# A change to a kernel

A Trainium2 kernel in raw Bass. Each change is traced through the code before it is run; then its result is given, and at the end why.

## The inputs

From the reference program:

~~~python
D_MODEL = 1024
BATCH = 1
SEQ = 256
DEPTH = 2
HEAD_DIM = 64
RET_HEADS = 4
RET_DK = 64
RET_DV = 128
DIL_HEADS = 4
SB_HEADS = 4
MIX_WIDTH = RET_HEADS * RET_DV + DIL_HEADS * HEAD_DIM + SB_HEADS * HEAD_DIM
IN_SIZES = (RET_HEADS * RET_DK, RET_HEADS * RET_DK, RET_HEADS * RET_DV, RET_HEADS * RET_DV,
            DIL_HEADS * HEAD_DIM, DIL_HEADS * HEAD_DIM, DIL_HEADS * HEAD_DIM,
            SB_HEADS * HEAD_DIM, SB_HEADS * HEAD_DIM, SB_HEADS * HEAD_DIM)
IN_WIDTH = sum(IN_SIZES)
D_FF = 2816
BLOCK = 128
RET_CHUNK = 128
WINDOWS = (128, 512, 2048)
DILATIONS = (1, 4, 16)
ROPE_THETA = 10000.0
ALPHA = (2.0 * DEPTH) ** 0.25
BETA = (8.0 * DEPTH) ** -0.25
LN_EPS = 1e-5
GN_EPS = 1e-6
FFN_RES = 0.5
N_MOD = 9
GRID_W = 64
CTX_LEN = 256
N_Q_HEADS = 8
N_KV_HEADS = 2
ATTN_WIDTH = N_Q_HEADS * HEAD_DIM
KV_WIDTH = N_KV_HEADS * HEAD_DIM
Q_BLOCK = 128
POOL_WINDOWS = (2, 4, 8, 16)
N_POOL_GROUPS = 4
POOL_GROUP_DIM = 128
CONV_WIDTH = D_MODEL
CONV_K = 3
def setup_inputs(seed=0):
    out = dict(first_inputs(seed))
    for name, value in second_inputs(seed + 1).items():
        if name != "x":
            out[name + "_2"] = value
    return out
def setup_inputs(seed=0):
    import zlib
    import numpy as np
    out = dict(_drawn_inputs(seed))
    spreads = {}
    factors = {'b_ada': 5.326,
     'ctx_2': 8.0,
     'c_ctx_2': 5.193,
     'b_mod_2': 8.0,
     'q_norm_g_2': 8.0,
     'k_norm_g_2': 8.0,
     'pool_scale_2': 8.0}
    for name, (base, spread) in spreads.items():
        noise = np.random.default_rng([zlib.crc32(name.encode()), seed]).standard_normal(out[name].shape)
        drawn = base * np.exp(spread * noise) if base else spread * noise
        out[name] = __import__('jax').numpy.asarray(drawn.astype(out[name].dtype))
    for name, factor in factors.items():
        out[name] = (out[name] * factor).astype(out[name].dtype)
    return out
~~~

## The kernel

This version passes the check below. Parts that the changes do not touch are left out, as marked.

~~~python
from contextlib import ExitStack
import numpy as np
import concourse.bass as bass
from concourse import mybir
F32 = mybir.dt.float32
R32 = mybir.dt.float32r
ALU = mybir.AluOpType
ACT = mybir.ActivationFunctionType
AX_X = mybir.AxisListType.X
P = 128
S = 256
TT = S // P
# ... lines 13 to 107 left out
def build(nc, A, out):
    with ExitStack() as ctx:
# ... lines 110 to 169 left out
        psum = ctx.enter_context(nc.psum_tensor("psum", [P, 8, 512], F32))
# ... lines 171 to 290 left out
        m_pe = steps("mixer_pe", "p30 p31 p40 p41 p50 qk2 p51 qk3 p00 qk4 qk5 A0 p01 A1 B0 p10 C0 A2 B1 p11 C1 A3 B2 p20 C2 "
                     "qk0 qk1 B3 A4 C3 A5 C4 C5 p21 out".split())
        m_act = steps("mixer_act", "ev30 ev31 ev40 ev41 ev50 qk2 ev51 ev00 qk4 exp0 ev01 ln1 PT0 ev10 exp2 a1 ev11 PT2 ln3 "
                      "ev20 qk0 a3 gn_sqrt ev21 silu_g".split())
        m_dve = steps("mixer_dve", "rot1 qk3 qk5 max0 p0 na1 rot0 lk1 max2 s1 y0 am1 p2 y1 na3 lk3 y2 qk1 s3 r4 am3 r5 y3 "
                      "gn_var y".split())
# ... lines 297 to 323 left out
        before = {}
# ... lines 325 to 334 left out
        def expert_landed(layer, s, e, first):
            return e * 32 + (slot_landed(f"moe{layer}", s) - (32 if KC - SPARE <= s < KC and not first else 0))
        block = ctx.enter_context(nc.Block())
        @block.sync
        def _(sp):
            def mod_bias_row(job, first=False):
                if not first:
# ... lines 342 to 399 left out
            for l in range(LAYERS):
                ffn_stream(l, 0)
                def mix_chunks(first, end):
                    for n in range(first, end):
# ... lines 404 to 521 left out
        def _(pool):
# ... lines 523 to 553 left out
            def set_cond(job, first=False):
                if not first:
# ... lines 556 to 603 left out
        def _(pe):
            ident = K["ident"]
            def keep_running(bank, n):
                for _ in range(n):
                    pe.matmul(psum[:, bank, 0:256], ident[:, :], K["ones"][:, :].unsqueeze(1).to_broadcast([P, 2, P]),
                              start=True, stop=True, skip_group_check=True)
            def mod_quarter(job, done, c, bank=6, first=None):
                if c == 0:
                    if first is None:
                        pe.wait_ge(mod_taken, job)
                    pe.wait_ge(cond_set, done + 1)
                if first is None:
# ... lines 616 to 618 left out
                w = W_mod[:, c % 2, :] if first is None else first_mod[4 * job + c]
# ... lines 620 to 648 left out
            def turn_tiles(first, waits=None):
                for t in range(TT):
                    if waits:
                        keep_running(0 if t else 7, waits[t])
                    turn_tile(first + t, t)
                if waits:
                    keep_running(0, waits[2])
# ... lines 656 to 716 left out
            def mixer(l):
# ... lines 718 to 731 left out
                def row_sum(n):
                    mod_sum(l * JOBS_LAYER + (FIRST_JOBS + PAIRS + n), MIX_BANK[n], mix_acc[n])
                def heads_turned(g, bank):
                    kind, hb = g // 2, g % 2
                    for n, col in enumerate((QCOL[kind], KCOL[kind])):
                        for t in range(TT):
                            ins = pe.transpose(psum[:, bank, S * n + P * t:S * n + P * t + P],
                                               proj[:, t, col + P * hb:col + P * hb + P], ident[:, :])
                    ins.then_inc(m_pe.sig(f"qk{g}"), 1)
                def scores(b):
                    kind, hb = ATT[b]
                    for hh in range(2):
                        q, k_ = qm[:, NH * kind + 2 * hb + hh, :], kT[:, 2 * kind + hb, :]
                        bk = psum[:, 4 + 2 * (b % 2) + hh, :]
                        if kind == DIL:
                            pe.matmul(bk[:, 0:P], q[:, 0:P], k_[:, 0:P], start=True, stop=True)
                            ins = pe.matmul(bk[:, P:3 * P], q[:, P:S], k_[:, :], start=True, stop=True)
                        else:
                            pe.matmul(bk[:, 0:S], k_[:, 0:P], q[:, :], start=True, stop=True)
                            ins = pe.matmul(bk[:, S:3 * P], k_[:, P:S], q[:, P:S], start=True, stop=True)
                    ins.then_inc(m_pe.sig(f"A{b}"), 1)
                def second(b):
                    kind, hb = ATT[b]
                    bk = psum[:, 4 + 2 * (b % 2):6 + 2 * (b % 2), :]
                    if kind == DIL:
                        pe.wait_ge(m_dve.s, m_dve.at(f"p{b}", l))
                        for hh in range(2):
                            for c in range(3):
                                ins = pe.transpose(bk[:, hh, P * c:P * c + P], att[b % 2][:, hh, P * c:P * c + P], ident[:, :])
                    else:
                        pe.wait_ge(m_dve.s, m_dve.at(f"lk{b}", l))
                        for hh in range(2):
                            lk = stb_z[:, hh, :]
                            pe.matmul(bk[:, hh, 0:3 * P], K["later"][:, :], lk, start=True, stop=False, skip_group_check=True)
                            ins = pe.matmul(bk[:, hh, P:S], K["ones"][:, :], lk[:, S:3 * P], start=False, stop=True,
                                            skip_group_check=True)
                    ins.then_inc(m_pe.sig(f"B{b}"), 1)
                def values(b):
                    kind, hb = ATT[b]
                    if kind == DIL:
                        pe.wait_ge(m_act.s, m_act.at(f"PT{b}", l))
                    elif kind == STB:
                        pe.wait_ge(m_dve.s, m_dve.at(f"am{b}", l))
                    else:
                        pe.wait_ge(m_dve.s, m_dve.at(f"r{b}", l))
                    for hh in range(2):
                        h, w = 2 * hb + hh, VW[kind]
                        pT = dil_pT[:, hh, :] if kind == DIL else att[b % 2][:, hh, :]
                        v = proj[:, :, VCOL[kind] + w * h:VCOL[kind] + w * h + w]
                        if kind == RET:
                            o = [psum[:, t, w * h:w * h + w] for t in range(TT)]
                        else:
                            o = [psum[:, 1 + kind, S * t + w * h:S * t + w * h + w] for t in range(TT)]
                        pe.matmul(o[0], pT[:, 0:P], v[:, 0, :], start=True, stop=True)
                        pe.matmul(o[1], pT[:, P:S], v[:, 0, :], start=True, stop=False)
                        ins = pe.matmul(o[1], pT[:, S:3 * P], v[:, 1, :], start=False, stop=True)
                    ins.then_inc(m_pe.sig(f"C{b}"), 1)
                project(3, 0, 4)
                project(3, 1, 5)
                project(4, 0, 6)
                row_sum(0)
                project(4, 1, 7)
                pe.wait_ge(m_act.s, m_act.at("ev30", l))
                project(5, 0, 4)
                row_sum(1)
                pe.wait_ge(m_act.s, m_act.at("ev40", l))
                pe.wait_ge(m_dve.s, m_dve.at("rot1", l))
                heads_turned(2, 6)
                pe.wait_ge(m_act.s, m_act.at("ev31", l))
                project(5, 1, 5)
                pe.wait_ge(m_act.s, m_act.at("ev41", l))
                heads_turned(3, 7)
                project(0, 0, 0)
                row_sum(2)
                pe.wait_ge(m_act.s, m_act.at("ev51", l))
                heads_turned(4, 6)
                pe.wait_ge(m_dve.s, m_dve.at("qk3", l))
                heads_turned(5, 7)
                scores(0)
                project(0, 1, 1)
# ... lines 812 to 817 stand in the diff
                values(0)
                scores(2)
                second(1)
                pe.wait_ge(m_act.s, m_act.at("ev01", l))
                project(1, 1, 1)
                pe.wait_ge(mod_taken, l * JOBS_LAYER + (FIRST_JOBS + 2 * PAIRS - 2))
                values(1)
                scores(3)
                second(2)
                pe.wait_ge(m_act.s, m_act.at("ev10", l))
                project(2, 0, 0)
                pe.wait_ge(m_dve.s, m_dve.at("y0", l))
                values(2)
                pe.wait_ge(m_dve.s, m_dve.at("rot0", l))
                heads_turned(0, 4)
                heads_turned(1, 5)
                pe.wait_ge(m_act.s, m_act.at("ev11", l))
                row_sum(3)
                second(3)
                pe.wait_ge(m_act.s, m_act.at("qk0", l))
# ... lines 838 to 843 stand in the diff
                pe.wait_ge(mod_taken, l * JOBS_LAYER + (FIRST_JOBS + 2 * PAIRS - 1))
                values(4)
                values(5)
                project(2, 1, 4)
                keep_running(7, 8)
                turn(y_tok, lambda t: (m_dve.s, m_dve.at("y", l)))
                turned(l * 4 + 2)
                times_rows(uT, lambda u: slot(MIX_IN_USES + u), lambda: row_sum(4)).then_inc(m_pe.sig("out"), 1)
            for job in range(FIRST_JOBS):
                for c in range(4):
                    if 4 * job + c == 6:
                        pe.wait_ge(s_const, 16 * (len(CONSTS) - len(MIXER_ONLY)))
                        turn_tiles(1)
                        keep_running(3, 9)
                    if 4 * job + c == 7:
                        keep_running(3, 2)
                    mod_quarter(job, job, c, bank=job, first=job)
            for job in range(FIRST_JOBS):
                pe.wait_ge(mod_taken, job + 1)
                for h in range(2):
                    ins = pe.matmul(psum[:, 2, 8 * job + h:8 * job + 8:2], first_row[job][:, P * h:P * h + P], ident[:, 0:97:32],
                                    start=True, stop=True)
            ins.then_inc(pe_cols, 1)
            keep_running(3, 12)
            for l in range(LAYERS):
                if l:
                    turn_tiles(6 * l + 1, (15, 8, 5))
                turned(l * 4)
                ffn(l, 0)
                turn_tiles(6 * l + 3, (11, 8, 3))
                turned(l * 4 + 1)
                mixer(l)
                turn_tiles(6 * l + 5, (0, 11, 5))
                turned(l * 4 + 3)
                ffn(l, 1)
            turn(ctx_tok, lambda t: (s_ctx, 16))
            pe.wait_ge(tr_act, 10)
            def in_slot(phase, s):
                pe.wait_ge(landed[s], slot_landed(phase, s))
                return s
            for t in range(TT):
                turn_tile(13 + t, t)
                s = in_slot("in", MIXIN_S[2]) if t == 0 else MIXIN_S[2]
                if t == 0:
                    pe.wait_ge(pn_var, 11)
                for kc in range(KC):
                    ins = pe.matmul(psum[:, t, 0:256], ctx_uT[:, kc, P * t:P * t + P], part(W[:, s, :], 0, KC, 256)[:, kc, :],
                                    start=(kc == 0), stop=(kc == KC - 1))
                ins.then_inc(m2_pe.sig(f"c{t}"), 1)
            turned(9)
            for t, b in ((0, 0), (0, 1), (1, 0), (1, 1), (0, 2), (1, 2)):
                if t == 0 and b < 2:
                    pe.wait_ge(m2_act.s, m2_act.at(f"c{b}"))
                for n, g in enumerate(((0, 1), (2,), (3, 4))[b]):
                    s = in_slot("in", MIXIN_S[g]) if t == 0 else MIXIN_S[g]
                    for kc in range(KC):
                        ins = pe.matmul(psum[:, 3 * t + b, 256 * n:256 * n + 256], uT[:, kc, P * t:P * t + P],
                                        part(W[:, s, :], 0, KC, 256)[:, kc, :], start=(kc == 0), stop=(kc == KC - 1))
                ins.then_inc(m2_pe.sig(f"p{t}{b}"), 1)
            pe.wait_ge(m2_act.s, m2_act.at("p12"))
            pe.wait_ge(m2_dve.s, m2_dve.at("rope"))
            for n, src in enumerate((ctx_kv[:, 0, 0:P], ctx_kv[:, 1, 0:P], proj2[:, 0, 512:640], proj2[:, 1, 512:640])):
                ins = pe.transpose(psum[:, 4, P * n:P * n + P], src, ident[:, :])
            ins.then_inc(m2_pe.sig("kT"), 1)
            for j in range(4):
                for t in range(TT):
                    c = S * (j % 2) + P * t
                    ins = pe.transpose(psum[:, 5 + j // 2, c:c + P], proj2[:, t, P * j:P * j + P], ident[:, :])
            ins.then_inc(m2_pe.sig("q"), 1)
            pe.wait_ge(s_const2, 16 * len(CONSTS2))
            for i in range(2):
                for g in (2 * i, 2 * i + 1):
                    for t in range(TT):
                        ins = pe.matmul(psum[:, 2 + i, S * (g % 2):S * (g % 2) + S], proj2[:, t, 768 + P * g:768 + P * g + P],
                                        pool_c[:, g, t, :], start=(t == 0), stop=(t == TT - 1))
                ins.then_inc(m2_pe.sig(f"pool{i}"), 1)
            pe.wait_ge(m2_act.s, m2_act.at("q"))
            pe.wait_ge(m2_dve.s, m2_dve.at("q"))
            def qk2(n):
                h, t = n // 2, n % 2
                pe.matmul(psum[:, 4 + n % 2, :], qm[:, 2 * (h % 4) + h // 4, P * t:P * t + P], kT2[:, :],
                          start=True, stop=True).then_inc(m2_pe.sig(f"S{n}"), 1)
            def prob_turned(n):
                pe.wait_ge(m2_act.s, m2_act.at(f"e{n}"))
                for c in range(4):
                    ins = pe.transpose(psum[:, 6 + n % 2, P * c:P * c + P], prob[:, n % 2, P * c:P * c + P], ident[:, :])
                ins.then_inc(m2_pe.sig(f"T{n}"), 1)
            qk2(0)
            qk2(1)
            for i in range(2):
                pe.wait_ge(m2_dve.s, m2_dve.at(f"pool{i}"))
                for g in (2 * i, 2 * i + 1):
                    ins = pe.matmul(psum[:, 2 + i, S * (g % 2):S * (g % 2) + S], w_grp[:, g, :], pooledT[:, g, :],
                                    start=True, stop=True)
                ins.then_inc(m2_pe.sig(f"grp{i}"), 1)
            prob_turned(0)
            qk2(2)
            for n in range(16):
                h, t = n // 2, n % 2
                if n < 15:
                    prob_turned(n + 1)
                pe.wait_ge(m2_act.s, m2_act.at(f"PT{n}"))
                kv = 128 + HD * (h // 4)
                for c, v in enumerate((ctx_kv[:, 0, kv:kv + HD], ctx_kv[:, 1, kv:kv + HD],
                                       proj2[:, 0, 512 + kv:512 + kv + HD], proj2[:, 1, 512 + kv:512 + kv + HD])):
                    ins = pe.matmul(psum[:, t, HD * h:HD * h + HD], probT[:, n % 2, P * c:P * c + P], v,
                                    start=(c == 0), stop=(c == 3))
                ins.then_inc(m2_pe.sig(f"V{n}"), 1)
                if n < 13:
                    qk2(n + 3)
            pe.wait_ge(m2_dve.s, m2_dve.at("y"))
            for b in range(2):
                for q in range(2):
                    for t in range(TT):
                        c = P * (2 * b + q)
                        ins = pe.transpose(psum[:, 4 + b, S * q + P * t:S * q + P * t + P], proj2[:, t, c:c + P], ident[:, :])
                ins.then_inc(m2_pe.sig(f"yT{b}"), 1)
            pe.wait_ge(m2_act.s, m2_act.at("yT0"))
            pe.wait_ge(m2_dve.s, m2_dve.at("yT1"))
            times_rows(uT, lambda u: in_slot("out", MIXOUT_S[u])).then_inc(m2_pe.sig("out"), 1)
            def experts(layer):
                for t in range(TT):
                    if t:
                        keep_running(1, 4)
                    turn_tile(15 + 4 * layer + t, t)
                    if t:
                        keep_running(1, 3)
                        turned(10 + 2 * layer)
                    for kc in range(KC):
                        if t == 0:
                            turned_first(10 + 2 * layer, kc)
                        ins = pe.matmul(psum[:, 0, EXPERTS * t:EXPERTS * t + EXPERTS], uT[:, kc, P * t:P * t + P],
                                        part(w_router[:, layer, :], 0, KC, EXPERTS)[:, kc, :], start=(kc == 0), stop=(kc == KC - 1))
                ins.then_inc(r_pe.sig("logits"), 1)
                keep_running(1, 4)
                pe.wait_ge(r_dve.s, r_dve.at("aff", layer))
                for t in range(TT):
                    ins = pe.transpose(psum[0:EXPERTS, 5, P * t:P * t + P], routeT[:, t, EXPERTS:2 * EXPERTS], ident[:, :])
                ins.then_inc(r_pe.sig("affT"), 1)
                keep_running(1, 13)
                pe.wait_ge(r_dve.s, r_dve.at("slot", layer))
                for t in range(TT):
                    ins = pe.transpose(psum[:, 5, EXPERTS * t:EXPERTS * t + EXPERTS], route[0:EXPERTS, 3, P * t:P * t + P],
                                       ident[0:EXPERTS, 0:EXPERTS])
                ins.then_inc(r_pe.sig("slotT"), 1)
                keep_running(1, 2)
                pe.wait_ge(r_dve.s, r_dve.at("sel", layer))
                for kc in range(KC):
                    for t in range(TT):
                        ins = pe.matmul(psum[:, kc, 0:FEW], x_tok[:, t, P * kc:P * kc + P], sel[:, t, 0:FEW],
                                        start=(t == 0), stop=(t == TT - 1))
                    ins.then_inc(r_pe.sig(f"g{kc}"), 1)
                pe.wait_ge(r_act.s, r_act.at("g6", layer))
                pe.wait_ge(r_dve.s, r_dve.at("g7", layer))
                def gate_up(e, first=False, extra=False):
                    pe.wait_ge(e_set, e + (EXPERTS * layer + 1))
                    for b in range(KC):
                        if extra and b < SPARE:
                            pe.wait_ge(spare_landed[b], 32 * layer + 32)
# ... lines 1003 to 1008 stand in the diff
                            ins = pe.matmul(psum[32 * q:32 * q + 32, 4, :].rearrange("p (g n) -> p g n", g=2),
                                            xe_now[:, b, :], w[:, :, q, :], start=(b == 0), stop=(b == KC - 1),
                                            skip_group_check=True)
                        ins.then_inc(e_pe.sig(f"k{b}"), 1)
                def gates_turned():
                    for t in range(TT):
                        ins = pe.transpose(psum[:, 7, P * t:P * t + P], G_now[:, t, :], ident[:, :])
                    ins.then_inc(e_pe.sig("gT"), 1)
                def gather_rest(kc):
                    if kc >= 4:
                        pe.wait_ge(*((r_dve.s, r_dve.at(f"s{kc - 4}", layer)) if kc % 2 else (r_act.s, r_act.at(f"s{kc - 4}", layer))))
                    for t in range(TT):
                        ins = pe.matmul(psum[:, kc % 4, FEW:512], x_tok[:, t, P * kc:P * kc + P], sel[:, t, FEW:512],
                                        start=(t == 0), stop=(t == TT - 1))
                    ins.then_inc(r_pe.sig(f"s{kc}"), 1)
                def hidden_turned(e):
                    pe.wait_ge(e_dve.s, e_dve.at("h", e + EXPERTS * layer))
                    for j in range(2):
                        ins = pe.transpose(psum[:, 5, P * j:P * j + P], e_h[:, P * j:P * j + P], ident[:, :])
                    ins.then_inc(e_pe.sig("hT"), 1)
                def down(e, first=False):
                    pe.wait_ge(e_act.s, e_act.at("hT", e + EXPERTS * layer))
# ... lines 1031 to 1036 stand in the diff
                                            part(W[:, s, :], 0, 2, D)[:, c % 2, 256 * q:256 * q + 256],
                                            start=(c == 0), stop=(c == KC - 1), skip_group_check=True)
                        if c % 2:
# ... lines 1040 to 1045 stand in the diff
                        pe.wait_ge(r_act.s, r_act.at("s6", layer))
                        pe.wait_ge(r_dve.s, r_dve.at("s7", layer))
                    for tt in range(TT):
                        for h in range(2):
                            ins = pe.matmul(psum[:, 2 * tt + h, :], GT[:, P * tt:P * tt + P], R[:, 512 * h:512 * h + 512],
                                            start=first, stop=True, skip_group_check=True)
                        ins.then_inc(e_out, 1)
                def expert_end(e):
                    gates_turned()
                    hidden_turned(e)
                    down(e)
                    added(e)
                gate_up(0, first=True)
                gates_turned()
                hidden_turned(0)
                down(0, first=True)
                gate_up(1, extra=True)
                pe.wait_ge(r_dve.s, r_dve.at("rest", layer))
                for kc in range(KC):
                    gather_rest(kc)
                added(0, first=True)
                expert_end(1)
                with pe.Fori(2, EXPERTS) as e:
                    gate_up(e)
                    expert_end(e)
            experts(0)
            turn_tiles(17, (11, 8, 5))
            turned(11)
            for fb in range(KC):
                if fb >= 2:
                    pe.wait_ge(cv_dve.s, cv_dve.at(f"f{fb - 2}"))
                for n, p in ([(n, p) for p in range(3) for n in range(3)] if fb == 0 else
                             [(n, p) for n in range(3) for p in range(3)]):
                    at = 3 * fb + n
                    if p == 0:
                        pe.wait_ge(conv_high, at + 1)
                    if p == 1 and at == 0:
                        pe.wait_ge(u_low, 5)
                    if p == 2:
                        pe.wait_ge(conv_low, at + 1)
                    w = conv_lo[n] if p == 2 else conv_hi[at % 5]
                    u = u_lo if p == 1 else u_hi
                    o = psum[:, 4 + 2 * (fb % 2) + n // 2, S * (n % 2):S * (n % 2) + S]
                    for kc in range(KC):
                        ins = pe.matmul(o, w[:, kc, :], u[:, kc, :], start=(n != 1 and p == 0 and kc == 0),
                                        stop=(p == 2 and kc == KC - 1), skip_group_check=True)
                    if (n, p) == (0, 2):
                        ins.then_inc(cv_pe.sig(f"f{fb}a"), 1)
                ins.then_inc(cv_pe.sig(f"f{fb}"), 1)
            keep_running(0, 6)
            pe.wait_ge(cv_dve.s, cv_dve.at("f7"))
            times_rows(conv_yT, lambda u: in_slot("cout", u)).then_inc(cv_pe.sig("out"), 1)
            experts(1)
        @block.scalar
        def _(act):
            copy = ACT.Identity
            def mod_row(job, row=mod_out):
                act.wait_ge(mod_taken, job + 1)
                act.dma_start(mod_rows[ds(job, 1), :].rearrange("a (h n) -> (a h) n", h=4), row[0:97:32, :]
                              ).then_inc(mod_stored, 16)
            def turn(inst):
                for b in range(2):
                    act.wait_ge(tr_pe, inst * 4 + (b + 1))
                    for q in range(2):
                        ins = act.activation(uT[:, 2 * b + q, :], psum[:, 4 + b, S * q:S * q + S], copy)
                ins.then_inc(tr_act, 1)
            def turn_tiles(inst, s, split=False):
                act.wait_ge(tr_pe, inst * 4 + 3)
                for kc in range(KC // 2):
                    src = psum[:, 6, P * kc:P * kc + P]
                    ins = act.activation(uT[:, kc, P:S], src, copy, bias=u_shift[:, kc:kc + 1], scale=u_scale[:, kc:kc + 1])
                if split:
                    act.drain()
                    ins = act.activation(u_hi[:, 0:4, :], uT[:, 0:4, :], copy)
                ins.then_inc(tr_act, 1)
            def turn_first(inst, s):
                act.wait_ge(cols_ready, s + 1)
                for kc in range(KC):
                    if kc % 4 == 0:
                        act.wait_ge(tr_pe, inst * 4 + kc // 4 + 1)
# ... lines 1126 to 1395 left out
        def _(dve):
# ... lines 1397 to 1583 left out
            def mixer(l):
                if l == 0:
                    dve.wait_ge(s_mixer_const, 16 * len(MIXER_ONLY))
                def mixer_blocks(n, first=0, end=KC):
                    job = l * JOBS_LAYER + (FIRST_JOBS + PAIRS + n)
                    mod_blocks(job, job - FIRST_JOBS - (1 if n in (1, 2) else 0), first, end, mix_acc[n])
# ... lines 1590 to 1984 left out
~~~

## The check

Each version is built for the chip and then run in the instruction-level simulator with its race detector on. The run must end, and the outputs must be finite and agree with the reference within bounds. A version can fail by a data race, a semaphore race, a deadlock, NaN or inf, wrong values, a read of memory that it has not written, or a refusal by the build. The simulator fills memory that was never written with NaN and refuses most reads of bytes that still belong to an earlier tile.

## Change 1, to the kernel above

~~~diff
--- before.py
+++ after.py
@@ -812,6 +812,7 @@
                 pe.wait_ge(m_act.s, m_act.at("qk4", l))
                 pe.wait_ge(m_dve.s, m_dve.at("qk5", l))
                 scores(1)
+                keep_running(2, 6)
                 second(0)
                 pe.wait_ge(m_act.s, m_act.at("ev00", l))
                 project(1, 0, 0)
@@ -838,6 +839,7 @@
                 pe.wait_ge(m_dve.s, m_dve.at("qk1", l))
                 scores(4)
                 pe.wait_ge(m_dve.s, m_dve.at("y1", l))
+                keep_running(3, 3)
                 values(3)
                 scores(5)
                 pe.wait_ge(m_act.s, m_act.at("ev20", l))
@@ -1003,6 +1005,8 @@
                             w = part(spare[b], 0, 2, 4, 256) if b < 6 else spare[b].rearrange("p (g q) n -> p g q n", g=2)
                         else:
                             s = b if first else ring_slot(b)
+                            if not first and not extra and b >= 4:
+                                keep_running(5, 2)
                             pe.wait_ge(landed[s], expert_landed(layer, s, e, first))
                             w = part(W[:, s, :], 0, 2, 4, 256)
                         for q in range(4):
@@ -1031,6 +1035,8 @@
                     for c in range(KC):
                         s = KC + c // 2
                         if c % 2 == 0:
+                            if not first and c == 6:
+                                keep_running(5, 1)
                             pe.wait_ge(landed[s], expert_landed(layer, s, e, first))
                         for q in range(4):
                             ins = pe.matmul(psum[32 * q:32 * q + 32, 6, 0:256], e_hT[:, c % 2, 32 * (c // 2):32 * (c // 2) + 32],
@@ -1040,6 +1046,7 @@
                             ins.then_inc(e_pe.sig(f"d{c // 2}"), 1)
                 def added(e, first=False):
                     E = e + EXPERTS * layer
+                    keep_running(5, 2)
                     pe.wait_ge(e_act.s, e_act.at("R", E))
                     pe.wait_ge(e_dve.s, e_dve.at("R", E))
                     if first:
~~~

### Trace

1. The diff, in order. Hunk 1 adds six warm-up matmuls into bank 2, columns 0:256, between `scores(1)` and `second(0)`. Hunk 2 adds three into bank 3 after the `y1` wait, before `values(3)`. Hunk 3 adds two into bank 5 for each b from 4 to 7 of `gate_up`, when neither `first` nor `extra`. Hunk 4 adds one into bank 5 at c == 6 of `down`, when not `first`. Hunk 5 adds two into bank 5 at the head of `added`. No semaphore changes.

2. Operands. The helper reads `ident` and `K["ones"]` and writes 256 fp32 columns, 1 KiB, inside one 2 KiB bank. Both constants already feed PE in the mixer: `heads_turned` uses `ident`, and `second` uses `K["ones"]`. The expert phase already calls `keep_running(1, 4)`. No new name appears, and the operands are legal.

3. Clearing of accumulation bits. Each added matmul has `start=True`, and the Trainium skill (PSUM) says that this clears the bits of the whole bank on the quadrants written. Is a group open in the target bank? In hunk 3 the open group is in `psum[32 * q:32 * q + 32, 4, :]`, bank 4. In hunk 4 it is in bank 6. In hunk 5 the groups in banks 0 to 3 continue across experts, and bank 5 is outside them. In hunks 1 and 2, `values(0)` and `values(3)` open their groups afterwards. No open sum is hit.

4. Mixer banks. `1 + kind` places values outputs. Block 0 has PT0, so it is DIL; block 1 has lk1, so it is STB. `heads_turned(2, 6)` and `heads_turned(4, 6)` give kinds 1 and 2, making DIL bank 2 and STB bank 3, with RET in banks 0 and 1. Blocks 0 and 2 use bank 2, and blocks 1 and 3 use bank 3.

5. Hunk 2. Bank 3 last held `values(1)`, read by step y1. The printed order is `pe.wait_ge(m_dve.s, m_dve.at("y1", l))`, then the new matmuls, then `values(3)`. The wait covers them as it covers `values(3)`. PE matmuls complete in program order, so the real output lands last.

6. Hunk 1. Does any reader of bank 2 remain? Earlier in this layer the printed projections use banks 4 to 7, 0 and 1; turned heads use 6 and 7; scores use 4 to 7. `values(0)` is the first printed writer of bank 2 in the mixer, and it follows the new matmuls. The new matmuls stand behind `qk4` and `qk5`, whereas `values(0)` also stands behind p0 and PT0, so they write earlier than bank 2 was written before.

7. The candidates are `row_sum(0)` to `row_sum(2)`, into `MIX_BANK[n]`. Those values and the takers are left out. The wait `FIRST_JOBS + 2 * PAIRS - 2` directly before `values(1)` fits a row taken from bank 3, and the next fits `row_sum(3)` before `values(4)`. `values(0)` has no such wait, which suggests that bank 2 is not the late row's. Rows 0 and 1 were issued before the waits on `rot1` and `qk5`; whether one sits in bank 2 and is read after qk5 cannot be decided from printed lines. Older uses, such as `psum[:, 2, 8 * job + h...]` and FFN output, precede the normalized input of this mixer.

8. Hunk 3 loop. `gate_up(0, first=True)` and `gate_up(1, extra=True)` skip the call. At e = 2, b = 4, 5, 6, 7 give eight matmuls in bank 5, and the same for middle and last experts. The last bank 5 content is the hidden transpose of expert e-1. Could its reader be active? `down(e-1)` opened with `pe.wait_ge(e_act.s, e_act.at("hT", ...))`, and `e_hT` is the copy of it. That wait is passed before e starts. The next `hidden_turned(e)` overwrites bank 5 on PE.

9. Hunk 4. It lies after the same wait inside `down(e)`; at c = 6 bank 5 is already copied, and bank 6 holds the running group. Closed.

10. Hunk 5. For expert 0, `added` follows `down(0)` and hence hT of expert 0. `gate_up(1)` writes bank 4 and `gather_rest` writes `kc % 4`, banks 0 to 3. The early gather used bank 5 for kc = 5; the waits on `g6` and `g7` precede `gate_up`, and `hidden_turned(0)` already writes bank 5 behind them. Later writes to bank 5, in `turn_tiles(17, (11, 8, 5))` and the convolution, are PE writes in program order.

11. Progress. No wait or increment is added, so semaphore counts in `Fori` stay, and PE delays cannot form a cycle.

12. Weighing. The expert hunks close on the `hT` wait, hunk 2 on `y1`. The riskiest access is bank 2 in hunk 1, ordered by `qk4` and `qk5`, with no printed reader outstanding; the hidden `MIX_BANK` leaves a small chance of a race. The forecast is a pass.

Verdict before the run: it passes the check (chance of passing: 82 in 100).

### Result

The version passed the check. It also gave the right result on a Trainium2 chip.

## Why change 1 passed

A near version failed with a data race:

~~~text
PsumBankConflict: PSUM bank conflict (core 0): DVE READ(psum) and the earlier PE WRITE(psum) both use PSUM bank 6, partitions 0-31, and nothing orders them: the earlier instruction is PE instruction #1680 and engine DVE is only synchronized with PE instructions through #1673.
Prior Instruction I-2035 :  PE Matmult out=[dt.float32@psum_set+3072:[[4096, 128], [1, 256]]] in=[dt.float32@k_ones_set:[[128, 128], [0, 2], [1, 128]], dt.float32@k_ident_set:[[128, 128], [1, 128]]] start_tensor_calc=True stop_tensor_calc=True tile_size=(128, 128) tile_position=(0, 0) 
[cut]
~~~

From that version to this one:

~~~diff
--- before.py
+++ after.py
@@ -840,5 +840,5 @@
                 scores(4)
                 pe.wait_ge(m_dve.s, m_dve.at("y1", l))
-                keep_running(6, 3)
+                keep_running(3, 3)
                 values(3)
                 scores(5)
@@ -1006,4 +1006,6 @@
                         else:
                             s = b if first else ring_slot(b)
+                            if not first and not extra and b >= 4:
+                                keep_running(5, 2)
                             pe.wait_ge(landed[s], expert_landed(layer, s, e, first))
                             w = part(W[:, s, :], 0, 2, 4, 256)
@@ -1034,4 +1036,6 @@
                         s = KC + c // 2
                         if c % 2 == 0:
+                            if not first and c == 6:
+                                keep_running(5, 1)
                             pe.wait_ge(landed[s], expert_landed(layer, s, e, first))
                         for q in range(4):
@@ -1043,4 +1047,5 @@
                 def added(e, first=False):
                     E = e + EXPERTS * layer
+                    keep_running(5, 2)
                     pe.wait_ge(e_act.s, e_act.at("R", E))
                     pe.wait_ge(e_dve.s, e_dve.at("R", E))
~~~

The easiest place to break is the three matmuls before `values(3)`. Bank 3 is the right target because the printed order of `heads_turned` makes DIL kind 1 and STB kind 2, so `psum[:, 1 + kind, ...]` puts STB values in bank 3. Its last printed contents are those of `values(1)`, which DVE step `y1` appears to read (its lines are left out), and `pe.wait_ge(m_dve.s, m_dve.at("y1", l))` stands directly before the new call.

The near version had `keep_running(6, 3)` there. The message's offset 3072 is 6 × 512, bank 6. `second(3)` uses banks 6 and 7, because b % 2 is 1. The DVE steps `s3` and `am3` of block 3 stand after `y1` in `m_dve`, and the wait on `am3` comes only inside `values(3)`, after the warm-up. So `y1` covers neither. The reader is likely one of these two; the DVE lines are left out. Counting one instruction per matmul, #1673 would be the last matmul of `second(3)`: four in `scores(4)` and three warm-ups reach #1680.

The rule comes from the message and the Trainium skill's page on PSUM: two engines may not access one bank and quadrant unordered, whichever columns they use.

In the expert loop, bank 5 is safe through `pe.wait_ge(e_act.s, e_act.at("hT", ...))` in `down`, which precedes hunks 4 and 5 and, from the previous expert, hunk 3.

The trace in hindsight. The forecast was right. Step 5 decided it for the place where the near version failed, with steps 8 to 10 for bank 5.

Step 8 is false in "The last bank 5 content is the hidden transpose of expert e-1": after that transpose, `down` puts one warm-up matmul there and `added` two more. The transpose is still the last content in bank 5 that another engine must read, so its conclusion stands.

Steps 6 and 7 rested on left-out lines, the values of `MIX_BANK` and the readers of the row sums. The run settles that doubt for bank 2: no conflict was reported, and the result was right on the chip too.

To carry over. When a dummy matmul is placed in a PSUM bank, name the bank's last reader on another engine and check that its wait stands before the dummy, not only before the next real use of that bank.
